# A change to a kernel

A Trainium2 kernel in Tile. Each change is traced through the code before it is run; then its result is given, and at the end why.

## The inputs

From the reference program:

~~~python
D_MODEL = 1024
BATCH = 1
SEQ = 512
DEPTH = 2
HEAD_DIM = 64
ROT_DIM = HEAD_DIM // 4
ROPE_THETA = 500000.0
DIFF_HEADS = 4
DIFF_VDIM = 2 * HEAD_DIM
DIFF_QK_WIDTH = DIFF_HEADS * 2 * HEAD_DIM
DIFF_V_WIDTH = DIFF_HEADS * DIFF_VDIM
DIL_HEADS = 8
DIL_WIDTH = DIL_HEADS * HEAD_DIM
DIL_PATTERNS = ((128, 1), (512, 4), (2048, 16))
RNN_WIDTH = D_MODEL
LRU_BLOCKS = 16
LRU_BLOCK = RNN_WIDTH // LRU_BLOCKS
LRU_C = 8.0
CONV_WIDTH = 4
N_BRANCHES = 3
Q_BLOCK = 128
MEM_TOKENS = 256
XATTN_HEADS = 4
XATTN_HEAD_DIM = D_MODEL // XATTN_HEADS
FFN_HIDDEN = -(-8 * D_MODEL // (3 * 256)) * 256
DEEPNORM_ALPHA = (2 * DEPTH) ** 0.25
DEEPNORM_BETA = (8 * DEPTH) ** -0.25
LN_EPS = 1e-5
IN_SPLITS = (DIFF_QK_WIDTH, DIFF_QK_WIDTH, DIFF_V_WIDTH, RNN_WIDTH, RNN_WIDTH,
             DIL_WIDTH, DIL_WIDTH, DIL_WIDTH, N_BRANCHES * D_MODEL)
IN_WIDTH = sum(IN_SPLITS)
kernel_name = "hybrid_diffattn_rglru_dilated_deepnorm"
_drawn_inputs = setup_inputs
def setup_inputs(seed: int = 0) -> dict:
    key = jax.random.key(seed)
    ks = iter(jax.random.split(key, 32))
    nrm = lambda shape, scale: jax.random.normal(next(ks), shape, jnp.float32) * scale
    L, D = DEPTH, D_MODEL
    u = jax.random.uniform(next(ks), (L, RNN_WIDTH), jnp.float32, minval=0.9, maxval=0.999)
    p = u ** (1.0 / LRU_C)
    lru_lambda = jnp.log(p) - jnp.log1p(-p)
    return {
        "x": nrm((BATCH, SEQ, D), 1.0),
        "mem": nrm((BATCH, MEM_TOKENS, D), 1.0),
        "w_in": nrm((L, D, IN_WIDTH), D ** -0.5),
        "lam_qk": nrm((L, 4, HEAD_DIM), 0.1),
        "diff_subln": 1.0 + nrm((L, DIFF_VDIM), 0.05),
        "conv_w": nrm((L, CONV_WIDTH, RNN_WIDTH), CONV_WIDTH ** -0.5),
        "conv_b": nrm((L, RNN_WIDTH), 0.01),
        "gate_w": nrm((L, 2, LRU_BLOCKS, LRU_BLOCK, LRU_BLOCK), LRU_BLOCK ** -0.5),
        "gate_b": nrm((L, 2, RNN_WIDTH), 0.01),
        "lru_lambda": lru_lambda,
        "w_br_a": nrm((L, DIFF_V_WIDTH, D), DIFF_V_WIDTH ** -0.5),
        "w_br_b": nrm((L, RNN_WIDTH, D), RNN_WIDTH ** -0.5),
        "w_br_c": nrm((L, DIL_WIDTH, D), DIL_WIDTH ** -0.5),
        "w_out": nrm((L, D, D), D ** -0.5 * DEEPNORM_BETA),
        "ln1_g": 1.0 + nrm((L, D), 0.02),
        "ln1_b": nrm((L, D), 0.02),
        "xq": nrm((L, D, D), D ** -0.5),
        "xkv": nrm((L, D, 2 * D), D ** -0.5),
        "xo": nrm((L, D, D), D ** -0.5 * DEEPNORM_BETA),
        "ln2_g": 1.0 + nrm((L, D), 0.02),
        "ln2_b": nrm((L, D), 0.02),
        "w_up": nrm((L, D, 2 * FFN_HIDDEN), D ** -0.5),
        "w_down": nrm((L, FFN_HIDDEN, D), FFN_HIDDEN ** -0.5 * DEEPNORM_BETA),
        "ln3_g": 1.0 + nrm((L, D), 0.02),
        "ln3_b": nrm((L, D), 0.02),
    }
def setup_inputs(seed=0):
    import zlib
    import numpy as np
    out = dict(_drawn_inputs(seed))
    spreads = {}
    factors = {'diff_subln': 5.267, 'conv_b': 6.954, 'gate_b': 64.0}
    for name, (base, spread) in spreads.items():
        noise = np.random.default_rng([zlib.crc32(name.encode()), seed]).standard_normal(out[name].shape)
        drawn = base * np.exp(spread * noise) if base else spread * noise
        out[name] = __import__('jax').numpy.asarray(drawn.astype(out[name].dtype))
    for name, factor in factors.items():
        out[name] = (out[name] * factor).astype(out[name].dtype)
    return out
~~~

## The kernel

This version passes the check below.

~~~python
import math
from contextlib import ExitStack
import numpy as np
import concourse.bass as bass
import concourse.tile as tile
from concourse import mybir
from concourse.masks import make_identity
from concourse._compat import with_exitstack
F32 = mybir.dt.float32
F32R = mybir.dt.float32r
AF = mybir.ActivationFunctionType
ALU = mybir.AluOpType
AX = mybir.AxisListType
P = 128
D = 1024
S = 512
L = 2
MEM = 256
HID = 2816
NT = S // P
KT = D // P
ALPHA = (2 * L) ** 0.25
LN_EPS = 1e-5
COEF = 0.5 / ALPHA
EPS_LN = LN_EPS / (ALPHA * ALPHA)
GROUPS = ((0, 12), (12, 10))
OFF_AQ, OFF_AK, OFF_AV, OFF_RX, OFF_RG, OFF_CQ, OFF_CK, OFF_CV, OFF_GL = (
    0, 512, 1024, 1536, 2560, 3584, 4096, 4608, 5120)
NEG = -1.0e30
NCOLS = 65
class Step:
    def __init__(self, kind, chunks, **kw):
        self.kind = kind
        self.chunks = chunks
        self.act = None
        self.post = None
        self.pre = None
        self.need = ()
        self.pairs = 3
        self.__dict__.update(kw)
def make_program():
    chunks, steps = [], []
    def ch(name, l, k0, nk, c0, nc_):
        chunks.append((name, l, k0, nk, c0, nc_))
        return len(chunks) - 1
    def tile_step(name, l, c0, act, post, n0=0, n1=S, **kw):
        c = ch(name, l, 0, KT, c0, P)
        st = Step("a", [c], act=act, post=post, nk=KT, ncol=P, off=0, n0=n0, n1=n1, **kw)
        steps.append(st)
        return st
    def group(name, l, k0, nk, c0, act, post, pairs, tokens=NT, needs=None, pre=None):
        cs = [ch(name, l, k0 + 2 * k, 2, c0, 512) for k in range(nk // 2)]
        for t in range(tokens):
            st = Step("b", cs, act=act, post=post + (t,), t=t, pairs=pairs)
            if needs:
                st.need = tuple(n.format(t=t) for n in needs)
            if pre and t == 0:
                st.pre = pre
            steps.append(st)
    for l in range(L):
        def a_heads(h0, h1):
            for h in range(h0, h1):
                tile_step("w_in", l, OFF_AQ + P * h, "x", ("rope", l, "A", h, 0), pairs=6)
                tile_step("w_in", l, OFF_AK + P * h, "x", ("rope", l, "A", h, 1), pairs=6)
        if l == 0:
            a_heads(0, 2)
            group("w_in", l, 0, KT, OFF_AV, "x", ("v", l, "A"), 6)
            a_heads(2, 4)
        else:
            group("w_in", l, 0, KT, OFF_AV, "x", ("v", l, "A"), 6,
                  needs=("x%d_3_{t}" % (l - 1),))
            a_heads(0, 4)
        def c_pair(u):
            tile_step("w_in", l, OFF_CQ + P * u, "x", ("rope", l, "C", u, 0))
            tile_step("w_in", l, OFF_CK + P * u, "x", ("rope", l, "C", u, 1))
        def gates(br, *ns):
            for n in ns:
                tile_step("w_in", l, OFF_GL + {"A": 0, "B": D, "C": 2 * D}[br] + P * n, "x",
                          ("gate", l, br, n))
        def project(br, n):
            c = ch({"A": "w_br_a", "C": "w_br_c"}[br], l, 0, 4, P * n, 2 * P)
            for m in (0, 1):
                steps.append(Step("a", [c], act="o" + br, post=("merge", l, br, n + m), nk=4,
                                  ncol=2 * P, off=P * m, n0=0, n1=S, need=("o%s%d" % (br, l),)))
        group("w_in", l, 0, KT, OFF_CV, "x", ("v", l, "C"), 6)
        gates("A", *range(KT))
        c_pair(0)
        gates("C", 0)
        c_pair(1)
        project("A", 0)
        project("A", 2)
        c_pair(2)
        project("A", 4)
        project("A", 6)
        c_pair(3)
        for n in range(KT):
            st = tile_step("w_in", l, OFF_RX + P * n, "x", ("rx", l, n))
            if n == 0:
                st.pre = ("gw", l)
            tile_step("w_in", l, OFF_RG + P * n, "x", ("rg", l, n))
            if n < KT - 1:
                gates("C", n + 1)
            if n in (3, 4, 5, 7):
                project("C", {3: 0, 4: 2, 5: 4, 7: 6}[n])
        for n in range(KT):
            tile_step("w_in", l, OFF_GL + D + P * n, "x", ("gate", l, "B", n))
        for n in range(KT):
            tile_step("w_br_b", l, P * n, "oB", ("merge", l, "B", n), need=("oB%d" % l,),
                      pre=("mem", l) if n == 5 else None)
        for kt in range(2):
            tile_step("xkv", l, P * kt, "mem", ("memk", l, kt), n0=0, n1=MEM, pairs=5)
        for h in range(2):
            group("w_out", l, 0, KT, 512 * h, "m", ("ln", l, 1, h), 5,
                  needs=("m%d" % l,))
        for kt in range(2, KT):
            tile_step("xkv", l, P * kt, "mem", ("memk", l, kt), n0=0, n1=MEM, pairs=5)
        group("xkv", l, 0, KT, D, "mem", ("memv", l, 0), 6, tokens=2)
        for kt in range(KT):
            tile_step("xq", l, P * kt, "x", ("xq", l, kt), pairs=4,
                      need=tuple("x%d_1_%d" % (l, t) for t in range(NT)))
        group("xkv", l, 0, KT, D + 512, "mem", ("memv", l, 1), 5, tokens=2)
        for h in range(2):
            group("xo", l, 0, KT, 512 * h, "ox", ("ln", l, 2, h), 6,
                  needs=("ox%d_{t}" % l,))
        for gi, (j0, nj) in enumerate(GROUPS):
            if gi == 0:
                cs = [ch("w_up", l, 0, KT, HID * (i % 2) + P * (i // 2), P) for i in range(4)]
                for hf in range(2):
                    for i in range(4):
                        steps.append(Step(
                            "a", [cs[i]], act="x", nk=KT, ncol=P, off=0,
                            n0=256 * hf, n1=256 * hf + 256, bank="up%d" % i,
                            post=("up", l, i // 2, i % 2) if hf else None, pairs=6,
                            need=("x%d_2_%d" % (l, 2 * hf), "x%d_2_%d" % (l, 2 * hf + 1))))
            for j in range(j0 + (2 if gi == 0 else 0), j0 + nj):
                tile_step("w_up", l, P * j, "x", ("up", l, j, 0), pairs=6)
                tile_step("w_up", l, HID + P * j, "x", ("up", l, j, 1), pairs=6)
            for h in range(2):
                group("w_down", l, j0, nj, 512 * h, "h",
                      ("ln", l, 3, h) if gi else ("acc", l, h), 7)
    return chunks, steps
@with_exitstack
def kernel_body(
    ctx: ExitStack,
    tc: tile.TileContext,
    x_in: bass.AP,
    xT_in: bass.AP,
    memT_in: bass.AP,
    wts: bass.AP,
    cols_in: bass.AP,
    gw_in: bass.AP,
    lam_in: bass.AP,
    lnp_in: bass.AP,
    tabs_in: bass.AP,
    out: bass.AP,
):
    nc = tc.nc
    chunks, steps = make_program()
    NCH = len(chunks)
    cp = ctx.enter_context(tc.tile_pool(name="cp", bufs=1))
    big = ctx.enter_context(tc.tile_pool(name="big", bufs=1))
    psp = ctx.enter_context(tc.tile_pool(name="psp", bufs=1, space=bass.MemoryType.PSUM))
    ctx.enter_context(tc.manual_schedule())
    count = [0]
    def nm(s):
        count[0] += 1
        return "%s_%d" % (s, count[0])
    def a4(s, shape, dt=F32):
        return big.tile([P] + shape, dt, tag="a4", name=nm(s), bufs=37)
    def t2(s, width=S):
        return big.tile([P, width], F32, tag="t2", name=nm(s), bufs=16)
    def t2r(s):
        return big.tile([P, S], F32R, tag="t2", name=nm(s), bufs=16)
    def small(s):
        return big.tile([P, 16], F32, tag="sm", name=nm(s), bufs=24)
    def bank(s="ps"):
        return psp.tile([P, 512], F32, tag="bank", name=nm(s), bufs=8)
    def f(ap):
        return ap.bitcast(F32)
    V, A, G, T = nc.vector, nc.scalar, nc.gpsimd, nc.tensor
    def const(s, shape):
        return cp.tile([P] + shape, F32, tag=s, name=s)
    x_res = [const("x%d" % t, [D]) for t in range(NT)]
    tabs = const("tabs", [4, S])
    ropeC, ropeS, maskA, maskC = (tabs[:, i, :] for i in range(4))
    ident = const("ident", [P])
    cols = const("cols", [L, NCOLS])
    hb = const("hb", [L, 16])
    sp4 = const("sp4", [L, KT])
    nsp4 = const("nsp4", [L, KT])
    gain = const("gain", [L])
    neglam = const("neglam", [L])
    expo = const("expo", [1])
    def conv_w(l, k, n):
        return cols[:, l, k * 8 + n:k * 8 + n + 1]
    def conv_b(l, n):
        return cols[:, l, 32 + n:33 + n]
    last_use = [0] * NCH
    first_use = [None] * NCH
    for s, st in enumerate(steps):
        for c in st.chunks:
            last_use[c] = s
            if first_use[c] is None:
                first_use[c] = s
    raws, hi, lo = {}, {}, {}
    ptr = {"raw": 0, "split": 0}
    RAW_AHEAD = 3
    def load_raw():
        c = ptr["raw"]
        if c >= NCH:
            return
        raws[c] = a4("raw", [1024])
        nc.sync.dma_start(raws[c], wts[c])
        ptr["raw"] += 1
    def split_chunk(s):
        c = ptr["split"]
        while ptr["raw"] <= c:
            load_raw()
        h, lw, raw = a4("whi", [1024], F32R), a4("wlo", [1024], F32R), raws.pop(c)
        A.copy(h, raw)
        V.tensor_tensor(lw, raw, f(h), ALU.subtract)
        hi[c], lo[c] = h, lw
        ptr["split"] += 1
    def refill(s, pairs, limit):
        n = 0
        while ptr["split"] < NCH and n < limit:
            done = sum(1 for c in hi if last_use[c] <= s)
            if len(hi) - done >= pairs:
                break
            split_chunk(min(s, len(steps) - 1))
            n += 1
        for c in [c for c in hi if last_use[c] <= s]:
            del hi[c], lo[c]
        while ptr["raw"] < min(NCH, ptr["split"] + RAW_AHEAD):
            load_raw()
    acts = {}
    done = {}
    active, queue, fresh, arriving = [], [], [], []
    def mark(k):
        done[k] = done.get(k, 0) + 1
    goals = {}
    for l in range(L):
        goals["oA%d" % l] = goals["oC%d" % l] = 16
        goals["oB%d" % l] = KT
        goals["m%d" % l] = KT
        for t in range(NT):
            goals["ox%d_%d" % (l, t)] = 4
    def met(k):
        return done.get(k, 0) >= goals.get(k, 1)
    def step_side(g):
        try:
            next(g)
            return True
        except StopIteration:
            return False
    def advance():
        for g in list(active):
            if not step_side(g):
                active.remove(g)
        for _ in range(2 if queue and queue[0][0] == "x" else 1):
            if queue:
                g = queue.pop(0)[1]
                if step_side(g):
                    active.append(g)
        active.extend(fresh)
        fresh.clear()
        queue.extend(arriving)
        arriving.clear()
    def new_act(name, n):
        acts[name] = [(a4(name + "h", [2, S], F32R), a4(name + "l", [2, S], F32R))
                      for _ in range((n + 1) // 2)]
        return acts[name]
    def act_of(name, kt):
        h, lw = acts[name][kt // 2]
        return h[:, kt % 2, :], lw[:, kt % 2, :]
    def scores(sc, qk, c, i, w):
        qh, ql, kk = qk
        r = slice(64 * c, 64 * c + 64)
        T.matmul(sc[:, :w], qh[:, c, i * P:(i + 1) * P], kk[:, c, :w], start=True, stop=False)
        T.matmul(sc[:, :w], ql[r, i * P:(i + 1) * P], kk[r, c, :w], start=False, stop=True)
    def attn_a(l, h, i, qk):
        w = (i + 1) * P
        st = small("st")
        pr = [t2("pr"), t2("pr")]
        for c in range(2):
            sc = bank("sc")
            scores(sc, qk, c, i, w)
            V.tensor_tensor_reduce(pr[c][:, :w], sc[:, :w], maskA[:, (3 - i) * P:], -0.125, -NEG,
                                   ALU.add, ALU.min, st[:, c:c + 1])
        for c in range(2):
            A.activation(pr[c][:, :w], pr[c][:, :w], AF.Exp, scale=-1.0, bias=st[:, c:c + 1],
                         accum_out=st[:, 2 + c:3 + c])
        yield
        V.reciprocal(st[:, 4:6], st[:, 2:4])
        V.tensor_scalar(st[:, 6:7], st[:, 5:6], neglam[:, l:l + 1], None, ALU.mult)
        V.tensor_scalar(pr[0][:, :w], pr[0][:, :w], st[:, 4:5], None, ALU.mult)
        V.scalar_tensor_tensor(pr[0][:, :w], pr[1][:, :w], st[:, 6:7], pr[0][:, :w],
                               ALU.mult, ALU.add)
        yield
        tp = bank("tp")
        for j in range(i + 1):
            T.transpose(tp[:, j * P:(j + 1) * P], pr[0][:, j * P:(j + 1) * P], ident)
        wT = t2("wT")
        A.copy(wT[:, :w], tp[:, :w])
        yield
        o = bank("o")
        for j in range(i + 1):
            T.matmul(o[:, :P], wT[:, j * P:(j + 1) * P], acts["vA"][j][:, h * P:(h + 1) * P],
                     start=(j == 0), stop=(j == i))
        on = t2("on")
        A.activation(on[:, P:2 * P], o[:, :P], AF.Square, scale=1.0 / math.sqrt(P),
                     accum_out=st[:, 7:8])
        V.tensor_scalar(st[:, 8:9], st[:, 7:8], LN_EPS, None, ALU.add)
        G.tensor_tensor(st[:, 9:10], st[:, 8:9], expo, ALU.pow)
        V.tensor_scalar(on[:, :P], o[:, :P], st[:, 9:10], None, ALU.mult)
        yield
        ot = bank("ot")
        T.transpose(ot[:, :P], on[:, :P], ident)
        dh, dl = (a[:, i * P:(i + 1) * P] for a in act_of("oA", h))
        A.activation(dh, ot[:, :P], AF.Copy, scale=gain[:, l:l + 1])
        V.scalar_tensor_tensor(dl, ot[:, :P], gain[:, l:l + 1], f(dh), ALU.mult, ALU.subtract)
        mark("oA%d" % l)
    def attn_c(l, u, i, qk):
        w = (i + 1) * P
        st = small("st")
        pr = [t2("pr"), t2("pr")]
        for c in range(2):
            sc = bank("sc")
            scores(sc, qk, c, i, w)
            V.tensor_tensor_reduce(pr[c][:, :w], sc[:, :w], maskC[:, (3 - i) * P:], -0.125, -NEG,
                                   ALU.add, ALU.min, st[:, c:c + 1])
        for c in range(2):
            A.activation(pr[c][:, :w], pr[c][:, :w], AF.Exp, scale=-1.0, bias=st[:, c:c + 1],
                         accum_out=st[:, 2 + c:3 + c])
        yield
        V.reciprocal(st[:, 4:6], st[:, 2:4])
        for c in range(2):
            V.tensor_scalar(pr[c][:, :w], pr[c][:, :w], st[:, 4 + c:5 + c], None, ALU.mult)
        yield
        wT = [t2("wT"), t2("wT")]
        for c in range(2):
            tp = bank("tp")
            for j in range(i + 1):
                T.transpose(tp[:, j * P:(j + 1) * P], pr[c][:, j * P:(j + 1) * P], ident)
            A.copy(wT[c][:, :w], tp[:, :w])
        yield
        o = bank("o")
        for c in range(2):
            for j in range(i + 1):
                T.matmul(o[64 * c:64 * c + 64, :P],
                         acts["vC"][j][:, (2 * u + c) * 64:(2 * u + c + 1) * 64],
                         wT[c][:, j * P:(j + 1) * P], start=(j == 0), stop=(j == i))
        dh, dl = (a[:, i * P:(i + 1) * P] for a in act_of("oC", u))
        A.copy(dh, o[:, :P])
        V.tensor_tensor(dl, o[:, :P], f(dh), ALU.subtract)
        mark("oC%d" % l)
    def attn_x(l, h, i, q):
        st = small("st")
        sc = bank("sc")
        for k in range(2):
            T.matmul(sc[:, :MEM], q[:, k, i * P:(i + 1) * P],
                     acts["mk"][h // 2][:, 2 * (h % 2) + k, :], start=(k == 0), stop=(k == 1))
        pr = t2("pr")
        V.tensor_reduce(st[:, 0:1], sc[:, :MEM], axis=AX.X, op=ALU.max)
        V.tensor_scalar(st[:, 1:2], st[:, 0:1], -0.0625, None, ALU.mult)
        A.activation(pr[:, :MEM], sc[:, :MEM], AF.Exp, scale=0.0625, bias=st[:, 1:2],
                     accum_out=st[:, 2:3])
        V.reciprocal(st[:, 3:4], st[:, 2:3])
        V.tensor_scalar(pr[:, :MEM], pr[:, :MEM], st[:, 3:4], None, ALU.mult)
        yield
        tp = bank("tp")
        for j in range(2):
            T.transpose(tp[:, j * P:(j + 1) * P], pr[:, j * P:(j + 1) * P], ident)
        wT = t2("wT")
        A.copy(wT[:, :MEM], tp[:, :MEM])
        yield
        o = bank("o")
        for k in range(2):
            for j in range(2):
                T.matmul(o[:, k * P:(k + 1) * P],
                         acts["mv"][j][:, h * 256 + k * P:h * 256 + (k + 1) * P],
                         wT[:, j * P:(j + 1) * P], start=(j == 0), stop=(j == 1))
        oh, ol = acts["ox"][h]
        ov = o[:, :2 * P].rearrange("p (a b) -> p a b", a=2)
        A.copy(oh[:, :, i * P:(i + 1) * P], ov)
        V.tensor_tensor(ol[:, :, i * P:(i + 1) * P], ov, f(oh[:, :, i * P:(i + 1) * P]),
                        ALU.subtract)
        mark("ox%d_%d" % (l, i))
    lnst, lnp = {}, {}
    def ln_item(l, which, t, waits):
        st, xt = lnst.pop(t), x_res[t]
        gb, bb = lnp["g"], lnp["b"]
        V.bn_aggr(st[:, 12:14], st[:, 0:12])
        V.tensor_scalar(st[:, 14:15], st[:, 13:14], EPS_LN, None, ALU.add)
        G.tensor_tensor(st[:, 15:16], st[:, 14:15], expo, ALU.pow)
        V.scalar_tensor_tensor(xt, xt, st[:, 12:13], gb, ALU.subtract, ALU.mult)
        V.scalar_tensor_tensor(xt, xt, st[:, 15:16], bb, ALU.mult, ALU.add)
        if l == L - 1 and which == 3:
            nc.sync.dma_start(out[t * P:(t + 1) * P, :], xt)
            return
        for _ in range(waits):
            yield
        if t == 0:
            new_act("x", KT)
        for q in range(2):
            tp = bank("tp")
            for k in range(4):
                T.transpose(tp[:, k * P:(k + 1) * P],
                            xt[:, (4 * q + k) * P:(4 * q + k + 1) * P], ident)
            for k in range(2):
                xh, xl = acts["x"][2 * q + k]
                src = tp[:, 2 * k * P:2 * (k + 1) * P].rearrange("p (a b) -> p a b", a=2)
                dh, dl = xh[:, :, t * P:(t + 1) * P], xl[:, :, t * P:(t + 1) * P]
                A.copy(dh, src)
                V.tensor_tensor(dl, src, f(dh), ALU.subtract)
        mark("x%d_%d_%d" % (l, which, t))
    bt = {}
    def b_item(l, n):
        xc = bt.pop(("xc", n))
        yield
        yield
        gwt = acts["gw"][n // 4]
        zr, zi = bank("zr"), bank("zi")
        T.matmul(zr, gwt[:, n % 4, 0, :], xc, start=True, stop=True)
        T.matmul(zi, gwt[:, n % 4, 1, :], xc, start=True, stop=True)
        tr, ti = t2("tr"), t2("ti")
        A.activation(tr, zr, AF.Tanh, scale=0.5, bias=hb[:, l, n:n + 1])
        A.activation(ti, zi, AF.Tanh, scale=0.5, bias=hb[:, l, 8 + n:9 + n])
        yield
        if n % 2 == 0:
            bt["m"] = a4("m", [2, S])
        mp = bt["m"]
        a, m = t2("a"), mp[:, n % 2, :]
        A.activation(a, tr, AF.Exp, scale=nsp4[:, l, n:n + 1], bias=nsp4[:, l, n:n + 1])
        A.activation(tr, tr, AF.Tanh, scale=sp4[:, l, n:n + 1], bias=sp4[:, l, n:n + 1])
        A.activation(m, a, AF.Square)
        V.scalar_tensor_tensor(ti, ti, 1.0, xc, ALU.add, ALU.mult)
        yield
        V.scalar_tensor_tensor(m, m, 1.0, tr, ALU.add, ALU.mult)
        bt[("s", n)] = (a, ti, m)
        if n % 2 == 0:
            return
        yield
        A.activation(mp, mp, AF.Sqrt, scale=0.25)
        yield
        for k in (n - 1, n):
            a, ti, m = bt[("s", k)]
            G.tensor_tensor(ti, ti, m, ALU.mult)
        yield
        for k in (n - 1, n):
            a, ti, m = bt.pop(("s", k))
            V.tensor_tensor_scan(m, a, ti, 0.0, ALU.mult, ALU.add)
            V.scalar_tensor_tensor(m, bt.pop(("ge", k)), 0.5, m, ALU.mult, ALU.mult)
            dh, dl = act_of("oB", k)
            A.copy(dh, m)
            V.tensor_tensor(dl, m, f(dh), ALU.subtract)
            mark("oB%d" % l)
    store = {}
    def rope_item(ps, l, br, h, which):
        raw, sh = t2("raw"), t2("sh")
        A.copy(raw, ps)
        V.stream_shuffle(sh, ps, [(j + 8) % 16 if j < 16 else j for j in range(32)])
        G.tensor_tensor(raw, raw, ropeC, ALU.mult)
        G.tensor_tensor(sh, sh, ropeS, ALU.mult)
        yield
        st = a4("qk" + br, [2, S], F32R)
        a, b = slice(0, 64), slice(64, P)
        V.tensor_tensor(raw, raw, sh, ALU.add)
        A.copy(st[a, 0, :], raw[a])
        A.copy(st[b, 1, :], raw[b])
        yield
        if which == 0:
            ql = t2r("ql")
            V.tensor_tensor(ql[a], raw[a], f(st[a, 0, :]), ALU.subtract)
            V.tensor_tensor(ql[b], raw[b], f(st[b, 1, :]), ALU.subtract)
            nc.sync.dma_start(f(st[b, 0, :]), f(st[a, 0, :]))
            nc.sync.dma_start(f(st[a, 1, :]), f(st[b, 1, :]))
            store[br, h] = (st, ql)
            return
        V.tensor_tensor(st[b, 0, :], raw[a], f(st[a, 0, :]), ALU.subtract)
        V.tensor_tensor(st[a, 1, :], raw[b], f(st[b, 1, :]), ALU.subtract)
        qk = store.pop((br, h)) + (st,)
        if h == 0:
            new_act("o" + br, 4)
        make = attn_a if br == "A" else attn_c
        launch = [(br, make(l, h, i, qk)) for i in range(NT)]
        if done.get("v%s%d" % (br, l), 0) < NT:
            store.setdefault("wait" + br, []).extend(launch)
        else:
            arriving.extend(launch)
    def post_rope(ps, l, br, h, which):
        g = rope_item(ps, l, br, h, which)
        next(g)
        fresh.append(g)
    def post_v(ps, l, br, t):
        if t == 0:
            acts["v" + br] = []
        if t % 2 == 0:
            store["v"] = a4("v" + br, [2, S])
        d = store["v"][:, t % 2, :]
        acts["v" + br].append(d)
        A.copy(d, ps)
        mark("v%s%d" % (br, l))
        if t == NT - 1:
            arriving.extend(store.pop("wait" + br, []))
    def post_gate(ps, l, br, n):
        if n % 2 == 0:
            store["g", br, n // 2] = a4("g", [2, S])
        A.activation(store["g", br, n // 2][:, n % 2, :], ps, AF.Tanh, scale=0.5)
    def post_merge(ps, l, br, n):
        g = store["g", br, n // 2][:, n % 2, :]
        if br == "A":
            if n % 2 == 0:
                store[("acc", n // 2)] = a4("acc", [2, S])
            V.scalar_tensor_tensor(store[("acc", n // 2)][:, n % 2, :], g, 1.0, ps,
                                   ALU.add, ALU.mult)
            return
        acc = store[("acc", n // 2)][:, n % 2, :]
        V.scalar_tensor_tensor(g, g, 1.0, ps, ALU.add, ALU.mult)
        V.tensor_tensor(acc, acc, g, ALU.add)
        if br == "B":
            if n == 0:
                acts["m"] = []
            if n % 2 == 0:
                acts["m"].append((a4("mh", [2, S], F32R), a4("ml", [2, S], F32R)))
            dh, dl = act_of("m", n)
            A.copy(dh, acc)
            V.tensor_tensor(dl, acc, f(dh), ALU.subtract)
            mark("m%d" % l)
    def post_rx(ps, l, n):
        if n == 0:
            acts["oB"] = []
        if n % 2 == 0:
            acts["oB"].append((a4("bh", [2, S], F32R), a4("bl", [2, S], F32R)))
        xc = t2("xc")
        V.tensor_scalar(xc, ps, conv_w(l, 3, n), conv_b(l, n), ALU.mult, ALU.add)
        for k in range(2, -1, -1):
            V.scalar_tensor_tensor(xc[:, 3 - k:], ps[:, :S - 3 + k], conv_w(l, k, n), xc[:, 3 - k:],
                                   ALU.mult, ALU.add)
        bt[("xc", n)] = xc
        g = b_item(l, n)
        next(g)
        fresh.append(g)
    def post_rg(ps, l, n):
        q, ge = t2("gq"), t2("ge")
        A.activation(q, ps, AF.Square)
        V.tensor_scalar(q, q, 0.044715, 1.0, ALU.mult, ALU.add)
        V.tensor_tensor(q, q, ps, ALU.mult)
        A.activation(q, q, AF.Tanh, scale=math.sqrt(2.0 / math.pi))
        V.scalar_tensor_tensor(ge, q, 1.0, ps, ALU.add, ALU.mult)
        bt[("ge", n)] = ge
    def post_ln(ps, l, which, half, t):
        if half == 0:
            lnst[t] = small("ln")
            if t == 0:
                load_lnp(l, which)
        xs = x_res[t][:, half * 512:(half + 1) * 512]
        co = {1: COEF, 2: 1.0 / ALPHA, 3: COEF}[which]
        V.scalar_tensor_tensor(xs, ps, co, xs, ALU.mult, ALU.add)
        V.bn_stats(lnst[t][:, 6 * half:6 * half + 6], xs)
        if half == 1:
            waits = 3 if which == 1 or (which == 2 and t == NT - 1) else 1
            g = ln_item(l, which, t, waits)
            if step_side(g):
                fresh.append(g)
    def load_lnp(l, which):
        for i, k in enumerate("gb"):
            tl = a4("ln" + k, [1024])
            nc.sync.dma_start(tl, lnp_in[l, which - 1, i].partition_broadcast(P))
            lnp[k] = tl
    def post_acc(ps, l, half, t):
        xs = x_res[t][:, half * 512:(half + 1) * 512]
        V.scalar_tensor_tensor(xs, ps, COEF, xs, ALU.mult, ALU.add)
    def post_memk(ps, l, kt):
        if kt == 0:
            acts["mk"] = [a4("mk", [4, MEM]), a4("mk", [4, MEM])]
        A.copy(acts["mk"][kt // 4][:, kt % 4, :], ps[:, :MEM])
    def post_memv(ps, l, half, t):
        if half == 0 and t == 0:
            acts["mv"] = [a4("mv", [1024]), a4("mv", [1024])]
        A.copy(acts["mv"][t][:, 512 * half:512 * half + 512], ps)
        if half == 1 and t == 1:
            mark("vx%d" % l)
            arriving.extend(store.pop("waitX", []))
    def post_xq(ps, l, kt):
        h = kt // 2
        if kt == 0:
            new_act("ox", KT)
        if kt % 2 == 0:
            store["xq"] = a4("xq", [2, S])
        A.copy(store["xq"][:, kt % 2, :], ps)
        if kt % 2 == 1:
            items = [("x", attn_x(l, h, i, store["xq"])) for i in range(NT)]
            if h < 2 or "vx%d" % l in done:
                arriving.extend(items)
            else:
                store.setdefault("waitX", []).extend(items)
    def post_up(ps, l, j, which):
        if which == 0:
            g = t2("fg")
            A.activation(g, ps, AF.Tanh, scale=0.5)
            V.scalar_tensor_tensor(g, g, 1.0, ps, ALU.add, ALU.mult)
            store["fg", j] = g
            return
        g = store.pop(("fg", j))
        if j in (GROUPS[0][0], GROUPS[1][0]):
            acts["h"] = []
            store["j0"] = j
        if (j - store["j0"]) % 2 == 0:
            acts["h"].append((a4("hh", [2, S], F32R), a4("hl", [2, S], F32R)))
        dh, dl = act_of("h", j - store["j0"])
        V.tensor_tensor(g, g, ps, ALU.mult)
        A.copy(dh, g)
        V.tensor_tensor(dl, g, f(dh), ALU.subtract)
    POST = {"rope": post_rope, "v": post_v, "gate": post_gate, "merge": post_merge, "rx": post_rx,
            "rg": post_rg, "ln": post_ln, "acc": post_acc, "memk": post_memk, "memv": post_memv,
            "xq": post_xq, "up": post_up}
    def split_act(pairs, raws_):
        for (h, lw), r in zip(pairs, raws_):
            A.copy(h, r)
            V.tensor_tensor(lw, r, f(h), ALU.subtract)
    def pre_mem(l):
        rs = []
        acts["mem"] = []
        for q in range(2):
            r = a4("mraw", [4, MEM])
            nc.sync.dma_start(r, memT_in[:, 4 * q:4 * q + 4, :])
            h, lw = a4("mh", [4, MEM], F32R), a4("ml", [4, MEM], F32R)
            A.copy(h, r)
            V.tensor_tensor(lw, r, f(h), ALU.subtract)
            acts["mem"].append((h, lw))
    def pre_gw(l):
        acts["gw"] = []
        for q in range(2):
            g = a4("gw", [4, 2, P])
            nc.sync.dma_start(g, gw_in[l, :, 4 * q:4 * q + 4])
            acts["gw"].append(g)
    PRE = {"mem": pre_mem, "gw": pre_gw}
    banks = {}
    def emit_main(st):
        if st.kind == "a":
            key = getattr(st, "bank", None)
            if key is None:
                ps = bank("ps")
            else:
                if key not in banks:
                    banks[key] = bank("ps")
                ps = banks[key]
                if st.post:
                    del banks[key]
            c = st.chunks[0]
            for kt in range(st.nk):
                if st.act == "mem":
                    mh, ml = acts["mem"][kt // 4]
                    xh, xl = mh[:, kt % 4, :], ml[:, kt % 4, :]
                else:
                    xh, xl = act_of(st.act, kt)
                o = kt * st.ncol + st.off
                wh, wl = hi[c][:, o:o + P], lo[c][:, o:o + P]
                xh, xl = xh[:, st.n0:st.n1], xl[:, st.n0:st.n1]
                pv = ps[:, st.n0:st.n1]
                T.matmul(pv, wh, xh, start=(kt == 0), stop=False)
                T.matmul(pv, wh, xl, start=False, stop=False)
                T.matmul(pv, wl, xh, start=False, stop=(kt == st.nk - 1))
            return ps
        ps = bank("ps")
        n = 2 * len(st.chunks)
        for i in range(n):
            c = st.chunks[i // 2]
            if st.act == "mem":
                mh, ml = acts["mem"][i // 4]
                xh, xl = mh[:, i % 4, :], ml[:, i % 4, :]
            else:
                xh, xl = act_of(st.act, i)
            xh, xl = xh[:, st.t * P:(st.t + 1) * P], xl[:, st.t * P:(st.t + 1) * P]
            o = 512 * (i % 2)
            wh, wl = hi[c][:, o:o + 512], lo[c][:, o:o + 512]
            T.matmul(ps, xh, wh, start=(i == 0), stop=False)
            T.matmul(ps, xh, wl, start=False, stop=False)
            T.matmul(ps, xl, wh, start=False, stop=(i == n - 1))
        return ps
    load_raw()
    xr = []
    for q in range(4):
        r = a4("xr", [2, S])
        nc.sync.dma_start(r, xT_in[:, 2 * q:2 * q + 2, :])
        xr.append(r)
    load_raw()
    nc.sync.dma_start(tabs, tabs_in)
    new_act("x", KT)
    h0, l0, r0 = a4("whi", [1024], F32R), a4("wlo", [1024], F32R), raws.pop(0)
    A.copy(h0, r0)
    V.tensor_tensor(l0, r0, f(h0), ALU.subtract)
    hi[0], lo[0] = h0, l0
    ptr["split"] = 1
    split_act(acts["x"], xr)
    make_identity(nc, ident)
    V.memset(expo, -0.5)
    def setup_params():
        nc.sync.dma_start(cols, cols_in.rearrange("l p c -> p l c"))
        lq = t2("lq")
        nc.sync.dma_start(lq, lam_in.partition_broadcast(P))
        for t in range(NT):
            nc.sync.dma_start(x_res[t], x_in[t * P:(t + 1) * P, :])
        for l in range(L):
            A.activation(hb[:, l, :], cols[:, l, 40:56], AF.Copy, scale=0.5)
            li = 0.8 - 0.6 * math.exp(-0.3 * l)
            V.tensor_scalar(gain[:, l:l + 1], cols[:, l, 64:65], 1.0 - li, None, ALU.mult)
        s1 = small("s1")
        pr = t2("lp")
        for l in range(L):
            o = l * 256
            V.tensor_tensor(pr[:, o:o + 64], lq[:, o:o + 64], lq[:, o + 64:o + 128], ALU.mult)
            V.tensor_tensor(pr[:, o + 64:o + 128], lq[:, o + 128:o + 192], lq[:, o + 192:o + 256],
                            ALU.mult)
            V.tensor_reduce(s1[:, 2 * l:2 * l + 2],
                            pr[:, o:o + 128].rearrange("p (a b) -> p a b", a=2),
                            axis=AX.X, op=ALU.add)
        A.activation(s1[:, 4:8], s1[:, 0:4], AF.Exp)
        for l in range(L):
            li = 0.8 - 0.6 * math.exp(-0.3 * l)
            V.scalar_tensor_tensor(neglam[:, l:l + 1], s1[:, 5 + 2 * l:6 + 2 * l], -li,
                                   s1[:, 4 + 2 * l:5 + 2 * l], ALU.add, ALU.subtract)
    def setup_decay():
        s1, e, z, acc = small("s1"), small("e"), small("z"), small("acc")
        lam = cols[:, :, 56:64]
        zz, ee, aa = (t.rearrange("p (l n) -> p l n", l=2) for t in (z, e, acc))
        V.tensor_scalar(zz, lam, -1.0, None, ALU.mult)
        V.tensor_tensor(aa, zz, lam, ALU.max)
        A.activation(e, acc, AF.Exp, scale=-1.0)
        V.tensor_scalar(acc, e, 2.0, None, ALU.add)
        V.reciprocal(acc, acc)
        V.tensor_tensor(e, e, acc, ALU.mult)
        V.tensor_tensor(s1, e, e, ALU.mult)
        V.tensor_scalar(acc, s1, 1.0 / 21.0, None, ALU.mult)
        for k in range(9, 0, -1):
            V.scalar_tensor_tensor(acc, acc, 1.0 / (2 * k + 1), s1, ALU.add, ALU.mult)
        V.scalar_tensor_tensor(acc, acc, 1.0, e, ALU.add, ALU.mult)
        V.tensor_scalar(z, z, 0.0, 4.0, ALU.max, ALU.mult)
        fl = sp4.rearrange("p l n -> p (l n)")
        V.scalar_tensor_tensor(fl, acc, 8.0, z, ALU.mult, ALU.add)
        V.tensor_scalar(nsp4.rearrange("p l n -> p (l n)"), fl, -1.0, None, ALU.mult)
    prev = None
    refill(-1, 2, 1)
    for s, st in enumerate(steps):
        if s:
            refill(s - 1, steps[s - 1].pairs, 2)
        while ptr["split"] <= max(st.chunks):
            split_chunk(s)
        if prev is not None and prev[0].post:
            POST[prev[0].post[0]](prev[1], *prev[0].post[1:])
        if s == 1:
            setup_params()
        if s == 20:
            setup_decay()
        if st.pre:
            PRE[st.pre[0]](*st.pre[1:])
        advance()
        while not all(met(k) for k in st.need):
            print('forced', s, st.post, st.need)
            assert active or queue or fresh or arriving, (s, st.need)
            advance()
        prev = (st, emit_main(st))
    POST[prev[0].post[0]](prev[1], *prev[0].post[1:])
    while active or queue or fresh or arriving:
        advance()
_INS = ["x_in", "xT_in", "memT_in", "wts", "cols_in", "gw_in", "lam_in", "lnp_in", "tabs_in"]
def _tables():
    pos = np.arange(S, dtype=np.float32)
    half = 8
    inv = np.power(np.float32(500000.0), (-2.0 * np.arange(half, dtype=np.float32) / 16).astype(np.float32))
    ang = (pos[None, :] * inv[:, None].astype(np.float32)).astype(np.float32)
    cos, sin = np.cos(ang), np.sin(ang)
    tabs = np.zeros((P, 4, S), np.float32)
    tabs[:, 0, :] = 1.0
    for b in (0, 64):
        tabs[b:b + 8, 0], tabs[b + 8:b + 16, 0] = cos, cos
        tabs[b:b + 8, 1], tabs[b + 8:b + 16, 1] = -sin, sin
    d = 384 + np.arange(P)[:, None] - np.arange(S)[None, :]
    tabs[:, 2] = np.where(d >= 0, 0.0, NEG)
    c = ((d >= 0) & (d <= 128)).astype(int) + ((d >= 0) & (d % 4 == 0)) + ((d >= 0) & (d % 16 == 0))
    tabs[:, 3] = np.where(c > 0, 8.0 * np.log(np.maximum(c, 1)), NEG)
    return tabs
def _layout(inp):
    inp = {k: np.asarray(v) for k, v in inp.items()}
    chunks, _ = make_program()
    wts = np.empty((len(chunks), P, 1024), np.float32)
    for i, (name, l, k0, nk, c0, ncol) in enumerate(chunks):
        w = inp[name][l][k0 * P:(k0 + nk) * P, c0:c0 + ncol]
        wts[i] = w.reshape(nk, P, ncol).transpose(1, 0, 2).reshape(P, 1024)
    x = inp["x"].reshape(S, D)
    xT = x.T.reshape(KT, P, S).transpose(1, 0, 2)
    memT = inp["mem"].reshape(MEM, D).T.reshape(KT, P, MEM).transpose(1, 0, 2)
    cols = np.zeros((L, P, NCOLS), np.float32)
    gw = np.zeros((L, P, KT, 2, P), np.float32)
    lnp = np.empty((L, 3, 2, D), np.float32)
    for l in range(L):
        for k in range(4):
            cols[l, :, k * 8:(k + 1) * 8] = inp["conv_w"][l, k].reshape(8, P).T
        cols[l, :, 32:40] = inp["conv_b"][l].reshape(8, P).T
        for g in range(2):
            cols[l, :, 40 + 8 * g:48 + 8 * g] = inp["gate_b"][l, g].reshape(8, P).T
            for n in range(16):
                o = 64 * (n % 2)
                gw[l, o:o + 64, n // 2, g, o:o + 64] = inp["gate_w"][l, g, n]
        cols[l, :, 56:64] = inp["lru_lambda"][l].reshape(8, P).T
        cols[l, :, 64] = inp["diff_subln"][l]
        for i in range(3):
            lnp[l, i, 0] = inp["ln%d_g" % (i + 1)][l]
            lnp[l, i, 1] = inp["ln%d_b" % (i + 1)][l]
    return {"x_in": x, "xT_in": xT, "memT_in": memT, "wts": wts, "cols_in": cols, "gw_in": gw,
            "lam_in": inp["lam_qk"].reshape(-1), "lnp_in": lnp, "tabs_in": _tables()}
def kernel(**inputs):
    import concourse.bacc as _bacc
    from concourse.bass_utils import run_bass_kernel_spmd as _run
    laid = _layout(inputs)
    nc = _bacc.Bacc("TRN2", target_bir_lowering=False, num_devices=1)
    arrays, args = {}, []
    for name in _INS:
        a = np.ascontiguousarray(laid[name])
        arrays[f"in_{name}_dram"] = a
        args.append(nc.dram_tensor(f"in_{name}_dram", a.shape, F32, kind="ExternalInput").ap())
    args.append(nc.dram_tensor("out_0_dram", (S, D), F32, kind="ExternalOutput").ap())
    with tile.TileContext(nc) as tc:
        kernel_body(tc, *args)
    r = _run(nc, [arrays], core_ids=[0])
    return np.asarray(r.results[0]["out_0_dram"]).reshape(1, S, D)
~~~

## The check

Each version is built for the chip and then run in the instruction-level simulator with its race detector on. The run must end, and the outputs must be finite and agree with the reference within bounds. A version can fail by a data race, a semaphore race, a deadlock, NaN or inf, wrong values, a read of memory that it has not written, or a refusal by the build. The simulator fills memory that was never written with NaN and refuses most reads of bytes that still belong to an earlier tile. Tile gives a tile its slot at its first write; tiles of one tag take their slots in the order in which the code first writes them, while other ready work may be reordered; a deadlock over slots is found when the kernel is built. The race detector takes semaphore waits and drains, with what follows from them, as order. Queue order serves between TensorE's matmuls and transposes, except in the row-tile case below; on another engine it does not order a compute instruction's write after an earlier compute instruction's read, whatever the distance. It also counts as data races, when nothing orders them, two engines on one PSUM bank and 32-partition quadrant, reads included; two matmuls from different row tiles of one tiling mode into one bank and quadrant; and two Pool instructions in which different Q7 cores both read or both write the same 16 partitions, the cores being counted from each operand's start partition. A wait on an engine's compute instruction covers its earlier compute instructions. Most reads of SBUF or PSUM bytes last written under another tensor's name are refused, padding included.

## Change 1, to the kernel above

~~~diff
--- before.py
+++ after.py
@@ -202,7 +202,7 @@
             last_use[c] = s
             if first_use[c] is None:
                 first_use[c] = s
-    raws, hi, lo = {}, {}, {}
+    raws, hi, lo, late = {}, {}, {}, []
     ptr = {"raw": 0, "split": 0}
     RAW_AHEAD = 3
     def load_raw():
@@ -218,9 +218,15 @@
             load_raw()
         h, lw, raw = a4("whi", [1024], F32R), a4("wlo", [1024], F32R), raws.pop(c)
         A.copy(h, raw)
-        V.tensor_tensor(lw, raw, f(h), ALU.subtract)
         hi[c], lo[c] = h, lw
+        late.append((lw, raw, h, G if chunks[c][0] == "xkv" and chunks[c][4] < D else V))
         ptr["split"] += 1
+    def flush():
+        for lw, raw, h, eng in late:
+            eng.tensor_tensor(lw, raw, f(h), ALU.subtract)
+        late.clear()
+        while ptr["raw"] < min(NCH, ptr["split"] + RAW_AHEAD):
+            load_raw()
     def refill(s, pairs, limit):
         n = 0
         while ptr["split"] < NCH and n < limit:
@@ -231,8 +237,6 @@
             n += 1
         for c in [c for c in hi if last_use[c] <= s]:
             del hi[c], lo[c]
-        while ptr["raw"] < min(NCH, ptr["split"] + RAW_AHEAD):
-            load_raw()
     acts = {}
     done = {}
     active, queue, fresh, arriving = [], [], [], []
@@ -257,7 +261,7 @@
         for g in list(active):
             if not step_side(g):
                 active.remove(g)
-        for _ in range(2 if queue and queue[0][0] == "x" else 1):
+        for _ in range({"x": 2, "y": 4}.get(queue[0][0], 1) if queue else 0):
             if queue:
                 g = queue.pop(0)[1]
                 if step_side(g):
@@ -312,6 +316,7 @@
                      accum_out=st[:, 7:8])
         V.tensor_scalar(st[:, 8:9], st[:, 7:8], LN_EPS, None, ALU.add)
         G.tensor_tensor(st[:, 9:10], st[:, 8:9], expo, ALU.pow)
+        yield
         V.tensor_scalar(on[:, :P], o[:, :P], st[:, 9:10], None, ALU.mult)
         yield
         ot = bank("ot")
@@ -590,7 +595,7 @@
             store["xq"] = a4("xq", [2, S])
         A.copy(store["xq"][:, kt % 2, :], ps)
         if kt % 2 == 1:
-            items = [("x", attn_x(l, h, i, store["xq"])) for i in range(NT)]
+            items = [("x" if h < 3 else "y", attn_x(l, h, i, store["xq"])) for i in range(NT)]
             if h < 2 or "vx%d" % l in done:
                 arriving.extend(items)
             else:
@@ -742,11 +747,14 @@
         V.tensor_scalar(nsp4.rearrange("p l n -> p (l n)"), fl, -1.0, None, ALU.mult)
     prev = None
     refill(-1, 2, 1)
+    flush()
     for s, st in enumerate(steps):
         if s:
             refill(s - 1, steps[s - 1].pairs, 2)
         while ptr["split"] <= max(st.chunks):
             split_chunk(s)
+        if late and ptr["split"] - len(late) <= max(st.chunks):
+            flush()
         if prev is not None and prev[0].post:
             POST[prev[0].post[0]](prev[1], *prev[0].post[1:])
         if s == 1:
@@ -761,6 +769,7 @@
             assert active or queue or fresh or arriving, (s, st.need)
             advance()
         prev = (st, emit_main(st))
+        flush()
     POST[prev[0].post[0]](prev[1], *prev[0].post[1:])
     while active or queue or fresh or arriving:
         advance()
~~~

### Trace

1. The diff, in order.
- `late` joins `raws, hi, lo`. It is a Python list and names no buffer.
- `split_chunk` still emits `A.copy(h, raw)`, but the `lw` subtract goes into `late`. The engine is `G` for `xkv` chunks with c0 < D, otherwise `V`. Tag `a4`.
- `flush` emits those subtracts and then tops up raws to split+3. `refill` loses its top-up.
- `advance` launches 4 items for "y", 2 for "x", otherwise 1, and 0 on an empty queue.
- `attn_a` gains a yield after the Pool pow, so `o` (bank), `on` (t2) and `st` (sm) live across it.
- `post_xq` labels h=3 items "y".
- The main loop calls `flush` after the first refill, conditionally before POST, and after every `emit_main`.

2. Is `lo` always written before a matmul reads it? Late chunks are exactly the indices split-len(late)..split-1. The guard is `ptr["split"] - len(late) <= max(st.chunks)`. Start: chunk 0 is split by hand, `refill(-1, 2, 1)` splits chunk 1, and `flush()` writes its lo, so step 0 sees late empty. Step 1 uses chunk 1; its refill may split 2 and 3, giving 4-2=2 > 1, so they stay late until the end of the step. Step 2 then finds lo[2] written. A group whose last chunk is split in its own step has the lowest late index <= max, so it flushes before `emit_main`. `refill` deletes only chunks with last_use <= s, and a late chunk has not been used yet. Closed by the guard.

3. Is `raw` still intact when the later subtract reads it? The tuple keeps the same tile object, and the subtract is its last accessor, so Tile releases the slot only after it. The next `load_raw` is emitted after that subtract. Closed by the loop order inside `flush`.

4. Do raws run out? After any flush 3 are ahead; refill takes at most 2. Further splits go through `while ptr["raw"] <= c: load_raw()`. At the end `min(NCH, ...)` stops the loading.

5. Can the 37 `a4` slots deadlock? Take k late chunks in a step. The old order held 3 raws plus 2k tiles throughout POST and advance. The new one holds 3 raws (k of them late) plus k `whi` for k <= 3, that is 3+k. In the flush each `wlo` is written while its raw is live, a peak of 4+k, and then the raws return the count to 3+2k. With k=2: 5, then 6, then 7, against the old 7. With k=4: 4 raws and 4 his make 8, then 9, then 11, against the old 11. The end-of-step loads come after `emit_main(s)`, so the tiles of chunks last used at s are free to be waited on. No moment needs more than before. The order of first writes equals program order, and each waited slot is released by an instruction already emitted.

6. Is the Pool subtract legal? `raw`, `f(h)` and `lw` are `a4` tiles in SBUF, all [128,1024], starting at partition 0, so there is no PSUM operand. The Trainium skill, in its GPSIMD engine reference, gives each core its native 16 partitions for elementwise work, so core k touches the same 16 partitions in every such instruction. The output dtype is F32R on Pool, where the passing code had only F32 outputs. The Trainium skill does not say anything against it, nor does it confirm it. The subtraction raw-hi is an fp32 operation, and the exact integer path does not apply. Chunk tuple index 4 is c0: memk uses P*kt, at most 896, and memv uses 1024 or 1536, so the selection hits memk only. Tile orders ACT→Pool and Pool→TensorE. Residual risk: how the builder treats F32R from Pool.

7. Does the new yield overfill t2 (16)? In layer 1 count from the v group as T0-3 and the A heads as T4-11. k0 is POSTed at 6, its segments run in advances 7 and 8, and its items launch at 9-12. A1 launches at 13-16, A2 at 17-20, A3 at 21-24. Layer 0 meets the same numbers, since vA finishes in POST at step 8. After its launch an item holds 2, 1, 1, 1, 1 t2 tiles, 6 in steady state. `ql` is read only by `scores`, so ql0 dies at 12. At POST 12: attention items launched at 9, 10, 11 hold 1+1+2=4, ql0-2 are 3, and ropes k2, q3, k3 hold 1+2+2=5, total 12. A transient adds one or two. From 13 to 24 there are no new ropes, so 6+3 plus a few falls below 12; the ropes of `c_pair(0)` are POSTed from 25 on, when the A `ql` tiles are gone. It fits in 16.

8. PSUM: does `o` across the yield collide or exhaust the banks? One A item launches per ordinary advance, so one `o` waits at a time. With it stand one main bank and one working bank, against 8. The split `up` accumulators come only in the FFN. `o` has its own bank, so a main matmul beside its later read is in another bank. `st` costs one more of 24 small slots, also at step 20 with the four of `setup_decay`: about 6+4.

9. Is `oA` complete when `project("A", 0)` reads it? The last A item launches at 24. Its segments run in 25, 26, 27, 28 and 29, with `mark` in advance 29. Steps T24-25 are c_pair(0), T26 a gate, T27-28 c_pair(1), and T29 the first project. `advance()` precedes `while not all(met(k)...)`, so it is met, and a miss would merely force advances. `act_of("oA", h)` is resolved in the same layer.

10. "y" items: h=3 waits in `waitX` until `mark("vx%d")`, behind h=2. After release the launches go h2 by two, h2 by two, then four y. Each `attn_x` segment consumes its bank before the next generator runs, so banks do not pile up. t2 then holds 4 `pr` from y plus 2 `wT` from h2, plus one transient: 7. `mv` columns for h=3 are 768-1023, written by half 1 before the mark. `xo` at t waits on `ox%d_%d` with goal 4, which counts every head. If x and y are mixed at the head, two leave; that is harmless.

11. Empty queue: `... if queue else 0` guards `queue[0][0]`. A last item popped inside the loop meets the inner `if queue`.

12. Could the sync queue form a cycle? The raw DMAs now follow the matmuls and the subtract they wait on. The rope DMAs wait on earlier copies. All edges point backward in program order.

13. Weighing: no line yields a race, a missing write or an over-full tag. The riskiest new access is the delayed `wlo` write by Pool, closed for order by the guard on `max(st.chunks)` and by Tile's tracking. What stays open is F32R output from Pool at the build. The forecast is a pass.

Verdict before the run: it passes the check (chance of passing: 88 in 100).

### Result

The version passed the check.

## Why change 1 passed

A near version read memory that it had not written, or went out of bounds:

~~~text
RuntimeError: Attempt to read data for sbuf tensor wlo_867_4474 (id: 619) accessed memory that's potentially conflicting with
  - whi_831_4277 (line 169, id: 588)
~~~

From that version to this one:

~~~diff
--- before.py
+++ after.py
@@ -754,4 +754,5 @@
         while ptr["split"] <= max(st.chunks):
             split_chunk(s)
+        if late and ptr["split"] - len(late) <= max(st.chunks):
             flush()
         if prev is not None and prev[0].post:
~~~

The most fragile point is `lo[c]`: `split_chunk` now stores the tile and leaves its only write to `late`. In the near version `flush()` sits inside `while ptr["split"] <= max(st.chunks):`, so before `emit_main` it runs only if that loop splits something. When the step's own `refill` has already split the last needed chunk, the loop is skipped and `emit_main` reads `lo[c]` before the trailing `flush()` writes it.

The first `w_out` group of layer 0 shows this. The second `memk` step, just before it, holds 4 pairs, itself included. The next `refill` uses `memk`'s `pairs=5`, finds 3 and splits two, the first of which is the group's fourth chunk.

The message agrees: `wlo_867_4474` is read while its bytes still belong to `whi_831_4277`. The step is not printed, but counting the calls of `nm` gives the number 867 to the `wlo` of exactly that fourth chunk.

Here `if late and ptr["split"] - len(late) <= max(st.chunks):` tests the lowest late index, so every needed `wlo` is written first. The passing kernel wrote it inside `split_chunk`. The rule, a write before the first read, comes from the code and the message.

The trace in hindsight. Step 2 decided it: it isolates the late indices and closes on the guard.

Step 5 is false in "No moment needs more than before". The guarded `flush()` tops up raws before `emit_main`. At the second group-0 `w_down` half, one pair is left, `refill` adds two and the loop three, so k=5: 10+3=13 tiles against the old 10 there. Its "against the old 11" for k=4 is false as well: the old loop did not top up raws, so two splits by `refill` and two by the loop left 8+1=9.

Step 3, "The next `load_raw` is emitted after that subtract", fails there too: the loop loads the fourth and fifth raw first. None of this filled the 37 slots.

The pass settles that Pool's F32R output builds and simulates; the chip was not run.

To carry over. When a tile's only write is deferred to a list, check that the list is drained before the first reader even when an earlier refill, not the fallback loop, supplied the tile.
